# A change to a kernel

A Trainium2 kernel in raw Bass. Each change is traced through the code before it is run; then its result is given, and at the end why.

## The inputs

From the reference program:

~~~python
D_MODEL = 1024
BATCH = 1
SEQ = 1024
DEPTH = 2
DEC_BATCH = 8
DEC_SEQ = 8
PAST_LEN = 1024
PAGE_SIZE = 128
HEAD_DIM = 64
BLK = 128
DILATED = ((128, 1), (512, 4), (2048, 16))
N_DIL = len(DILATED)
H_A = D_MODEL // (2 * HEAD_DIM)
D_A = H_A * HEAD_DIM
QKV_A = N_DIL * 3 * D_A
D_B = D_MODEL // 2
GROUP_CH = 16
G_B = D_B // GROUP_CH
N_STATE = 64
H_C = D_MODEL // HEAD_DIM
KV_C = H_C // 4
WIN_C = 128
D_FF = 4 * D_MODEL
D_PLE = 256
N_AB = (DEPTH + 1) // 2
N_C = DEPTH // 2
RMS_EPS = 1e-6
NEG_INF = -1e30
kernel_name = 'hybrid_dilated_s5_sinkswa_decoder_step'
~~~

The reference program's inputs, by name, type and shape:

~~~text
x_prompt: float32 [1, 1024, 1024]
x_sample: float32 [8, 8, 1024]
cache_a1_kv: float32 [1, 8, 2, 128, 8, 64]
cache_a2_kv: float32 [1, 8, 2, 512, 8, 64]
cache_a3_kv: float32 [1, 8, 2, 1024, 8, 64]
state_b_re: float32 [1, 8, 32, 64]
state_b_im: float32 [1, 8, 32, 64]
cache_c_kv: float32 [1, 8, 2, 128, 4, 64]
p_prompt: float32 [2, 1, 1024, 256]
p_sample: float32 [2, 8, 8, 256]
w_in_ab: float32 [1, 1024, 5120]
w_out_ab: float32 [1, 1024, 1024]
ssm_a_re: float32 [1, 32, 64]
ssm_a_im: float32 [1, 32, 64]
ssm_log_dt: float32 [1, 32]
ssm_b_re: float32 [1, 32, 64, 16]
ssm_b_im: float32 [1, 32, 64, 16]
ssm_c_re: float32 [1, 32, 16, 64]
ssm_c_im: float32 [1, 32, 16, 64]
ssm_d: float32 [1, 512]
w_glu: float32 [1, 512, 512]
b_glu: float32 [1, 512]
w_in_c: float32 [1, 1024, 1536]
sinks_c: float32 [1, 16]
w_out_c: float32 [1, 1024, 1024]
g_pre_mix: float32 [2, 1024]
g_post_mix: float32 [2, 1024]
g_pre_ffn: float32 [2, 1024]
g_post_ffn: float32 [2, 1024]
g_ple: float32 [2, 1024]
w_ff1: float32 [2, 1024, 4096]
w_ff2: float32 [2, 4096, 1024]
w_ple: float32 [2, 256, 1024]
w_ple_gate: float32 [2, 1024, 1024]
~~~

## The kernel

This version passes the check below. Parts that the changes do not touch are left out, as marked.

~~~python
from contextlib import ExitStack, contextmanager
import concourse.bass as bass
from concourse import mybir
from concourse.alu_op_type import AluOpType as ALU
F32 = mybir.dt.float32
F32R = mybir.dt.float32r
ACT = mybir.ActivationFunctionType
AX = mybir.AxisListType.X
P = 128
D_MODEL = 1024
KC = D_MODEL // P
HEAD_DIM = 64
# ... lines 13 to 15 left out
NB, NS = 8, 8
SAMPLE = NB * NS
SEQ = 1024
# ... lines 19 to 23 left out
SEEN = (128, 512, 512)
# ... lines 25 to 33 left out
L_BLK, N_BLK = 8, SEQ // 8
# ... lines 35 to 52 left out
class Count:
    def __init__(self, sem):
        self.sem, self.base, self.extra = sem, 0, 0
# ... lines 56 to 58 left out
    def add(self, n=1):
        self.extra += n
        return self.at
@contextmanager
def turns(eng, n, per):
# ... lines 64 to 68 left out
    for c, k in per.items():
        assert c.extra == k, (c.sem, c.extra, k)
        c.base, c.extra = start[c] + n * k, 0
def build(nc, a):
    x_keep = nc.dram_tensor("x_keep", (P, KC, T), F32).ap()
    og = nc.dram_tensor("og", (3, SEQ, ROW), F32).ap()
    qk_keep = nc.dram_tensor("qk_keep", (P, 3, 8, SAMPLE), F32).ap()
    v_keep = nc.dram_tensor("v_keep", (SAMPLE, 3, 512), F32).ap()
    v_turn = nc.dram_tensor("v_turn", (SEQ, 512), F32).ap()
    u_turn = nc.dram_tensor("u_turn", (SAMPLE + SEQ, 512), F32).ap()
    s5_ca = nc.dram_tensor("s5_ca", (P, 2 * ST * 9 * 16), F32).ap()
# ... lines 80 to 85 stand in the diff
        def region(name, cols, *stages):
            made = []
            for stage in stages:
                with ExitStack() as s:
                    for n, c, dt in stage:
                        made.append(s.enter_context(nc.sbuf_tensor(n, [P, c], dt)))
# ... lines 92 to 96 left out
        def sem(name):
            return ctx.enter_context(nc.semaphore(name))
# ... lines 99 to 105 left out
        (_, tmp, rs, sq2, rst, side_lo, _, side_hi, q_st, sm, pr, pt, o_st, stat, vs_new, ks_new, sstat, og_in, c_w, ca_e, t_e, xt3, t_tab, h0, st_o, sx,
         ktc_sb, vc_in, cm_sb) = region(
# ... lines 108 to 112 left out
            [("vs_new", 3 * 512, F32), ("ks_new", 12 * SAMPLE, F32), ("sstat", 16, F32), ("og_in", 2 * 3 * ROW, F32), ("c_w", 128, F32)],
            [("ca_e", 2 * ST * 9 * 16, F32)],
            [("t_e", 2 * ST * N_BLK, F32), ("xt3", 1024, F32)],
            [("t_tab", 2 * ST * N_BLK, F32), ("h0", 2 * ST * NB, F32), ("st_o", 2 * ST + 2 * ST * NB, F32),
             ("sx", 4 * ST * NB, F32)],
            [("ktc_sb", 2048, F32), ("vc_in", 2048, F32), ("cm_sb", NB * SKC, F32)])
        (_, hid_hi0, hid_hi1, hid_lo0, hid_lo1, gate_hi, xd, v_sb, sc, ep, bc, bb, _, xt012, mix_in, ca, ub,
         kc_sb, vc_sb, qc_st, on_c) = region(
# ... lines 121 to 128 left out
            [("ca", 2 * ST * 9 * 16, F32), ("ub", L_BLK * 512, F32)],
            [("kc_sb", 2 * T, F32), ("vc_sb", 9 * 256, F32), ("qc_st", 2048, F32), ("on_c", 1024, F32)])
        hid_hi, hid_lo = (hid_hi0, hid_hi1), (hid_lo0, hid_lo1)
        (xa, z_hi, z_lo, sp_t, qb, qs, so, c_acc, bt, _, x12, _, bm_e, d_mat, _, b_mat,
         cs_s, cs_t, ocs, cstat) = region(
            "xa", KC * T,
            [("z_hi", 4 * T, F32R), ("z_lo", 4 * T, F32R)],
            [("sp_t", 12 * P, F32), ("qb", 768, F32), ("qs", 12 * SAMPLE, F32), ("so", 256, F32), ("c_acc", 1024, F32)],
            [("bt", 4096, F32), ("e3", 32, F32), ("x12", 2 * 2304, F32)],
            [("e4", 4128, F32), ("bm_e", 4096, F32)],
            [("d_mat", 4096, F32), ("e6", 512, F32), ("b_mat", 4096, F32)],
            [("cs_s", NB * SKC, F32), ("cs_t", 2048, F32), ("ocs", 512, F32), ("cstat", 64, F32)])
        (_, h_hi, h_lo, xd_late, ple, kt_sb0, kt_sb1, va, s_sb, sm_sb, hv, ut, rx, ys, ubs, _, zb_) = region(
# ... lines 142 to 146 left out
            [("hv", 2 * ST * S5_COLS, F32), ("ut", 32 * (N_BLK + NB), F32), ("rx", 4 * 1024, F32), ("ys", 512, F32),
             ("ubs", L_BLK * 512, F32)],
            [("e5", 12 * T, F32), ("zb", 4 * T, F32)])
        kt_sb = (kt_sb0, kt_sb1)
        psum = ctx.enter_context(nc.psum_tensor("psum", [P, 8, 512], F32))
        raw_in, hi_made, split, slot_done = sem("raw_in"), sem("hi_made"), sem("split"), sem("slot_done")
        full, free = sem("full"), (sem("free0"), sem("free1"))
        const_in = sem("const_in")
        x_half, x_in, x_out, x_made = sem("x_half"), sem("x_in"), sem("x_out"), sem("x_made")
        sq_made, sq_used, sums_read, inv_made = sem("sq_made"), sem("sq_used"), sem("sums_read"), sem("inv_made")
        tail_mm, tail_sq, tail_out, sig_made, kc_used, rst_mm = (
            sem(n) for n in ("tail_mm", "tail_sq", "tail_out", "sig_made", "kc_used", "rst_mm"))
        part_made, part_added, whole_sum = sem("part_made"), sem("part_added"), sem("whole_sum")
        scaled, hi_act, lo_made = sem("scaled"), sem("hi_act"), sem("lo_made")
        dve_own, act_own = sem("dve_own"), sem("act_own")
        q_ready, s_mm, s_masked, max_made, exp_made = (sem(n) for n in ("q_ready", "s_mm", "s_masked", "max_made", "exp_made"))
        pt_mm, pt_taken, pv_mm, o_made, o_out = (sem(n) for n in ("pt_mm", "pt_taken", "pv_mm", "o_made", "o_out"))
# ... lines 164 to 170 stand in the diff
        ssm_in, vec_act, u_out, ca_made, bt_made, bt_mm, b_evict, k_mm, k_evict, k_made, t_made, ca_parked, b_parked, k_parked, t_parked = (
            sem(n) for n in ("ssm_in", "vec_act", "u_out", "ca_made", "bt_made", "bt_mm", "b_evict", "k_mm", "k_evict",
                             "k_made", "t_made", "ca_parked", "b_parked", "k_parked", "t_parked"))
        kz_in, ub_in, bm_in, ubs_in, t_in, h0_in, d_in, ca_in, ys_out, ys_in = (
            sem(n) for n in ("kz_in", "ub_in", "bm_in", "ubs_in", "t_in", "h0_in", "d_in", "ca_in", "ys_out", "ys_in"))
        ut_mm, ut_act, ut_dve, v_mm, v_taken, ys_mm, ys_taken, hp_made, y_mm, y_taken, turn_mm, state_out = (
            sem(n) for n in ("ut_mm", "ut_act", "ut_dve", "v_mm", "v_taken", "ys_mm", "ys_taken", "hp_made", "y_mm",
                             "y_taken", "turn_mm", "state_out"))
        w_dif, w_exp, comb_made, so_made, mix_back, mix_high, mix_low = (
            sem(n) for n in ("w_dif", "w_exp", "comb_made", "so_made", "mix_back", "mix_high", "mix_low"))
        mix_out = (sem("mix_out0"), sem("mix_out1"))
        og_loaded = (sem("og_loaded0"), sem("og_loaded1"))
        def tiles(t, n):
            return t[:, :].rearrange("p (n c) -> p n c", n=n)
        XA, XD, TMP = tiles(xa, KC), tiles(xd, KC), tiles(tmp, 2)
# ... lines 186 to 195 left out
        TE, TT = (t[:, :].rearrange("p (c j b) -> p c j b", c=2, j=ST) for t in (t_e, t_tab))
        BM = b_mat[:, :].rearrange("p (c j k) -> p c j k", c=2, j=ST)
        DM = tiles(d_mat, 32)
        UB, UBS, YT = (t[:, :].rearrange("p (s f) -> p s f", s=L_BLK) for t in (ub, ubs, ub))
        UT, H0 = tiles(ut, 32), h0[:, :].rearrange("p (c j n) -> p c j n", c=2, j=ST)
        HV = hv[:, :].rearrange("p (c j n) -> p c j n", c=2, j=ST)
        V_CHUNKS = [(8 * z + j, n) for z in range(2) for j, n in ((0, 3), (3, 3), (6, 2))]
        V, VC, KCT = tiles(v_sb, 9), tiles(vc_sb, 9), tiles(kc_sb, 2)
# ... lines 204 to 208 left out
        def prompt_cols(g, i):
            if g == 0:
                return lambda x: x[:, :, bass.ds(SAMPLE + i * P, P)]
            if g == 1:
                return lambda x: x[:, :, bass.ds(SAMPLE + i[1] * 512 + i[0], P, 4)]
            return lambda x: x[:, :, bass.ds(SAMPLE + i, P, 8)]
# ... lines 215 to 222 left out
        def over_tiles(eng, g, per_tile, tile):
# ... lines 224 to 231 left out
            else:
# ... lines 233 to 236 left out
                first = 2 - g // 2
# ... lines 238 to 240 left out
        class Units:
            def __init__(self):
                self.full, self.done, self.free = Count(full), Count(slot_done), (Count(free[0]), Count(free[1]))
            def wait(self, eng, last):
                c = self.done if last else self.full
                eng.wait_ge(c.sem, c.add())
# ... lines 247 to 264 left out
        def _(sp):
            spl, stored, units = Count(split), Count(out_done), Units()
            made, oout, keeps = Count(o_made), Count(o_out), Count(kept)
            xin, xout, xm = Count(x_in), Count(x_out), Count(x_made)
            fed = [0]
            def feed(slot, first=False):
                if not first:
                    sp.wait_ge(split, spl.add())
                src = a["wall"][bass.ds(slot, 1), :, :].rearrange("a p n -> p (a n)")
                sp.dma_start(w_raw[:, :], src).then_inc(raw_in, 16)
            def feed_to(end):
                n = end - fed[0]
                if not fed[0]:
                    feed(0, first=True)
                    n, fed[0] = n - 1, 1
                if n > 0:
                    with turns(sp, n, {spl: 1}) as i:
                        feed(i + fed[0])
                fed[0] = end
            def store(dst, src):
                sp.dma_start(dst, src).then_inc(out_done, 16)
# ... lines 286 to 296 left out
            sp.dma_start(s5_k[:, :, 0:7 * 16], a["s5_zero"]).then_inc(kz_in, 16)
            feed_to(4)
            def load_keys(n, b):
                o = 0
                for g in range(3):
                    c = 4 * SEEN[g]
                    src = a["kt"][g].rearrange("n p (j r) -> n p j r", j=4)[bass.ds(n, 1), :, :, 0:SEEN[g]]
# ... lines 304 to 313 stand in the diff
                    for h in range(2):
                        src = a["v"][2].rearrange("n (i s) c -> s n i c", s=16)[2 * c + h, bass.ds(n, 1), :, :]
                        sp.dma_start(vb[64 * h:64 * h + 64, 512 * (5 + c):512 * (6 + c)],
                                     src.rearrange("n i c -> (n i) c")).then_inc(v_in[b], 16)
            def load_mask(z):
                sp.dma_start(sm_sb[:, :], a["smask"][bass.ds(z, 1), :, :].rearrange("z p c -> p (z c)")).then_inc(mask_in, 16)
            units.skip(4, 4)
            units.all_free(sp)
            sp.dma_start(u_turn[SAMPLE:SAMPLE + SEQ, :].rearrange("(t p) c -> p t c", p=P), V[:, 0:8, :]).then_inc(u_out, 16)
            sp.dma_start(u_turn[0:SAMPLE, :], V[0:SAMPLE, 8, :]).then_inc(u_out, 16)
            for g in range(3):
                first = W_QKV + 6 * g
                feed_to(first + 4)
                units.skip(4, 4)
                units.all_free(sp)
                w = min(ROWS[g], SEQ)
                if g:
                    sp.dma_start(v_turn.rearrange("(t p) c -> p t c", p=P), V[:, 0:8, :]).then_inc(v_out, 16)
                store(a["ovp"][g].rearrange("(t p) c -> p t c", p=P), V[:, 8 - w // P:8, :])
                store(a["ovs_new"][g], V[0:SAMPLE, 8, :])
                sp.dma_start(v_keep[:, g, :], V[0:SAMPLE, 8, :]).then_inc(kept, 16)
                feed_to(first + 5)
                if g:
                    sp.wait_ge(v_out, 16 * g)
                    sp.wait_ge(out_done, stored.at)
                    if g == 1:
                        for h in range(2):
                            sp.dma_start(V[:, h:8:2, :], v_turn.rearrange("(h n r) c -> h n r c", h=2, r=4)[h])\
                                .then_inc(v_turned, 16)
                    else:
                        sp.dma_start(V[:, 0:8, :], v_turn.rearrange("(n r) c -> n r c", r=8)).then_inc(v_turned, 16)
# ... lines 345 to 351 stand in the diff
                    sp.dma_start(s5_k[:, :, 7 * 16:15 * 16], bt[0:16, :].rearrange("p (g k) -> p g k", g=32)).then_inc(k_parked, 16)
# ... lines 353 to 358 stand in the diff
                store(a["okp"][g], XA[:, 4:8, PADS - w:PADS])
                store(a["oks_new"][g], XA[:, 4:8, 0:SAMPLE])
                sp.dma_start(qk_keep[:, g, :, :], XA[:, :, 0:SAMPLE]).then_inc(kept, 16)
                keeps.add(32)
                feed_to(first + 9)
                def tile(i, nk, before, after, g=g):
                    sp.wait_ge(o_made, made.add())
                    row = og[g]
                    if g == 0:
                        sp.dma_start(row[bass.ds(i * P, P), :], o_st[:, 0:ROW]).then_inc(o_out, 16)
                        oout.add(16)
                    elif g == 1:
                        dst = row.rearrange("(h n r) c -> h r n c", h=2, r=4)[i[1], bass.ds(i[0], 1), :, :]
                        sp.dma_start(dst.rearrange("r n c -> (r n) c"), o_st[:, 0:ROW]).then_inc(o_out, 16)
                        oout.add(16)
                    else:
                        dst = row.rearrange("(n r) c -> r n c", r=8)[bass.ds(i, 1), :, :]
                        sp.dma_start(dst.rearrange("r n c -> (r n) c"), o_st[:, 0:ROW]).then_inc(o_out, 16)
                        oout.add(16)
                if g < 2:
                    over_tiles(sp, g, {made: 1, oout: 16}, tile)
                else:
                    for t in range(8):
# ... lines 382 to 398 stand in the diff
                for b in range(2):
                    sp.wait_ge(ss_mm, smm.add())
                    load_keys(z * 2 + b, b)
                sp.wait_ge(ss_masked, masked.add())
                load_mask(z)
            def next_values(z):
                for b in range(2):
                    sp.wait_ge(kv_used, used.add())
                    load_values(z * 2 + b, b)
            def load_outputs(t):
                sp.dma_start(tiles(og_in, 2)[:, t % 2, :].rearrange("p (g c) -> p g c", g=3),
                             og[:, P * t:P * t + P, :].rearrange("g p c -> p g c")).then_inc(og_loaded[t % 2], 16)
            def mixed(t):
                sp.wait_ge(comb_made, t + 1)
# ... lines 413 to 418 stand in the diff
            for z in range(4):
                if z < 2:
# ... lines 421 to 448 stand in the diff
            sp.wait_ge(ys_out, 16)
            sp.dma_start(ys[0:SAMPLE, :], ys_turn.rearrange("n (s c) -> (n s) c", s=NS)).then_inc(ys_in, 16)
            sp.wait_ge(state_out, 1)
# ... lines 452 to 456 left out
            for layer in range(2):
# ... lines 458 to 466 left out
                feed_to(W_OUT[layer] + 7)
# ... lines 468 to 470 left out
                def copy_batch(n, layer=layer):
                    s = bass.ds(n, 1)
                    for g in ((2,) if layer == 0 else (0, 1)):
                        r = ROWS[g]
                        src = a["kt"][g].rearrange("n p (j r) -> n p j r", j=4)
                        store(a["oks"][g][s], src[s] if g == 2 else src[s, :, :, NS:r])
                        store(a["ovs"][g][s, 0:r - NS, :], a["v"][g][s, NS:r, :])
                    if layer == 1:
                        store(a["okc_s"][s, :, :, 0:ROWS_C - NS],
                              a["ktc"].rearrange("n p (j r) -> n p j r", j=2)[s, :, :, NS:ROWS_C])
                        store(a["ovc_s"][s, 0:ROWS_C - NS, :], a["vc"][s, NS:ROWS_C, :])
# ... lines 482 to 489 left out
                feed_to(W_PLE[layer])
# ... lines 491 to 495 left out
                if layer == 0:
# ... lines 497 to 511 left out
                    sp.dma_start(ktc_sb[:, :].rearrange("p (n c) -> p n c", n=NB), a["ktc"].rearrange("n p c -> p n c")).then_inc(sx_in, 16)
                    sp.dma_start(vc_in[:, :].rearrange("p (n c) -> p n c", n=NB), a["vc"].rearrange("n p c -> p n c")).then_inc(sx_in, 16)
                    sp.dma_start(cm_sb[:, :], a["cmask"]).then_inc(sx_in, 16)
# ... lines 515 to 522 left out
            sp.wait_ge(o_out, oout.at)
# ... lines 524 to 548 left out
        def _(pe):
# ... lines 550 to 580 left out
            def part_of_unit(slot, m, kc, c, XH, XL):
                WH, WL = halves(slot, KC)
# ... lines 583 to 622 left out
            def features(slot, XH, XL, kcs=KC, n_units=2, done=1, arriving=False, after={}, kcs_used=False):
                WH, WL = halves(slot, kcs)
                for m in range(n_units):
# ... lines 626 to 629 left out
                    for kc in range(kcs):
                        if arriving and m == 0:
                            pe.wait_ge(lo_made, lo.add())
                        for w, x in ((WH, XH), (WL, XH), (WH, XL)):
                            first, last = kc == 0 and w is WH and x is XH, kc == kcs - 1 and x is XL
# ... lines 635 to 647 left out
            def values(slot, XT=HH, XT_LO=HL, arriving=False):
                WH, WL = halves(slot, KC)
                for n, tt in enumerate(((0, 1, 2), (3, 4, 5), (6, 7), (8,))):
# ... lines 651 to 654 left out
                    def part_of(c, kc):
                        XH, XL = tokens[c](XT), tokens[c](XT_LO)
# ... lines 657 to 762 left out
            for g in range(3):
# ... lines 764 to 785 left out
                                                   CAE[rows, c, 4 * r + k, 0:8, :], start=c == 0, stop=c == 1)
                        mm.then_inc(k_mm, 1)
                slot_pairs(2, W_QKV + 6 * g + 2, HH, HL)
                u.all_free(pe)
# ... lines 790 to 796 stand in the diff
            qbm, kin, vin, ssm_, sse, stt_, spt_ = Count(qb_made), [Count(s) for s in k_in], [Count(s) for s in v_in], Count(ss_masked), Count(ss_norm), Count(st_taken), Count(spv_taken)
            som = Count(so_made)
            def pair_scores():
                for b in range(2):
# ... lines 801 to 807 left out
                for n in range(6):
                    g = n % 3
                    bank, first, width = (0, P + 64 * g, 64) if n < 3 else (g, 0, SEEN[g])
                    for b in range(2):
                        for j in range(4):
                            keys = KSN[:, 4 * g + j, :] if n < 3 else KK[g][b][:, j, :]
                            mm = pe.matmul(psum[32 * j:32 * j + 32, bank, first:first + width], QB[:, g, b, 32 * j:32 * j + 32], keys,
# ... lines 815 to 817 left out
            def pair_turned():
# ... lines 819 to 823 left out
                    pe.transpose(out, s_sb[:, o:o + P], ident[:, :])
                for g in range(3):
                    mm = pe.transpose(psum[0:64, 3, g * P:g * P + P], s_sb[:, P + 64 * g:P + 64 * g + 64], ident[:, :])
                mm.then_inc(st_mm, 1)
# ... lines 828 to 833 stand in the diff
                    for n in range(12):
                        rows = slice(0, 64 if n < 3 else P)
                        for j in range(4):
                            v = VSN[0:64, n, j * P:(j + 1) * P] if n < 3 else vb[:, n - 3, j * P:(j + 1) * P]
                            mm = pe.matmul(psum[32 * j:32 * j + 32, 6, b * P:b * P + P], PT[rows, n, 32 * j:32 * j + 32], v,
                                           start=n == 0, stop=n == 11)
                    mm.then_inc(kv_used, 1)
                pe.wait_ge(so_made, som.add())
                for b in range(2):
                    mm = pe.transpose(psum[:, 6, 256 + b * P:256 + b * P + P], so[:, b * P:b * P + P], ident[:, :])
                mm.then_inc(spv_mm, 1)
            pair_scores()
            for z in range(3):
                pair_turned()
                pair_scores()
# ... lines 849 to 855 stand in the diff
                    pe.wait_ge((ut_act, ut_dve)[r % 2], (r - 4) // 2 + 1)
# ... lines 857 to 863 stand in the diff
            pe.wait_ge(bm_in, 16)
# ... lines 865 to 870 stand in the diff
                    for c in range(2):
                        for h in range(2):
                            mm = pe.matmul(psum[64 * h:64 * h + 64, 2 * (i % 4) + c, j * (N_BLK + NB):(j + 1) * (N_BLK + NB)],
                                           BM[:, c, j0 + j, 64 * h:64 * h + 64], UT[:, 2 * (j0 + j) + h, :], start=True, stop=True)
                mm.then_inc(v_mm, 1)
            def block_outputs(r, bank, rows_out, cols, states):
                for k in range(4):
                    j = 4 * r + k
                    for h in range(2):
                        pe.matmul(psum[0:rows_out, bank + h, k * P:k * P + P], UT[:, 2 * j + h, cols], DM[:, 2 * j + h, :],
                                  start=True, stop=False)
                    for c in range(2):
                        for h in range(2):
                            rows = slice(64 * h, 64 * h + 64)
# ... lines 885 to 891 stand in the diff
                if r == 0:
                    pe.wait_ge(v_taken, 8)
                if r >= 2:
                    pe.wait_ge(ys_taken, 2 * (r - 1))
                block_outputs(r, 4 + 2 * (r % 2), NB, slice(N_BLK, N_BLK + NB), lambda c, j: H0[:, c, j, :]).then_inc(ys_mm, 1)
            for z in range(2):
# ... lines 898 to 909 left out
                for r in (2 * z, 2 * z + 1):
                    pe.wait_ge(y_taken, 2 * (r + 1))
                    for k in range(L_BLK):
# ... lines 913 to 930 left out
            for layer in range(2):
                if layer == 1:
# ... lines 933 to 940 left out
                    for t in range(9):
                        first = 0 if t == 8 else SAMPLE + t * P
                        mm = pe.transpose(psum[:, 6, 8 * t:8 * t + 8], rs[0:8, first:first + P], ident[0:8, 0:8])
                    mm.then_inc(rst_mm, 1)
                    slot_pairs(1, W_QC + 2, HL, HH)
                    slot_ready()
                    features(W_KC, HL, HH)
                    slot_ready()
# ... lines 949 to 955 stand in the diff
                    for n in range(NB):
                        o = (n % 2) * SKC
                        for out, keys in ((psum[:, n // 2, o:o + P], [KS[:, n, j] for j in range(2)]),
                                          (psum[:, n // 2, o + P:o + SKC], [KCT[:, j, 0:SAMPLE] for j in range(2)])):
# ... lines 960 to 1017 left out
        def _(act):
# ... lines 1019 to 1025 left out
            def log_of(dst, src):
                act.activation(dst, src, ACT.Ln, bias=param[:, C_EPS:C_EPS + 1]).then_inc(sums_read, 1)
                rd.add()
            def inverse_root(dst):
                act.wait_ge(sums_read, rd.at)
                act.activation(dst, dst, ACT.Exp, scale=-0.5).then_inc(inv_made, 1)
# ... lines 1032 to 1042 left out
            parts, wholes, squr = Count(part_added), Count(whole_sum), Count(sq_used)
            def high(dst, src, ready, n):
                act.wait_ge(ready, n)
                act.activation(dst, src, ACT.Copy).then_inc(hi_act, 1)
# ... lines 1047 to 1050 left out
            def take(dst, m, last, func=ACT.Copy, **kw):
                u.wait(act, last)
                act.activation(chunked(dst), UNIT[m % 2], func, **kw).then_inc(free[m % 2], 1)
# ... lines 1054 to 1058 left out
            def take_values(buf, cols):
                for n, (t, k) in enumerate(((0, 3), (3, 3), (6, 2), (8, 1))):
# ... lines 1061 to 1063 left out
                    act.activation(buf[rows, t:t + k, cols], psum[rows, 3 * s:3 * s + k, 0:256], ACT.Copy).then_inc(free[s], 1)
                    u.free[s].add()
            def attend(g, heads):
# ... lines 1067 to 1076 left out
                def tile(i, nk, before, after):
# ... lines 1078 to 1089 left out
                    def turned_out(k, nk):
# ... lines 1091 to 1093 left out
                        act.activation(pt[:, o:o + 512].rearrange("p (h c) -> p h c", h=2)[:, :, 0:nk * P],
                                       psum[:, 2 + k % 2, :].rearrange("p (h c) -> p h c", h=2)[:, :, 0:nk * P],
                                       ACT.Copy).then_inc(pt_taken, 1)
# ... lines 1097 to 1143 left out
            for k in range(2):
                take_values(V, slice(256 * k, 256 * k + 256))
            act.wait_ge(lo_made, lo.at)
            for g in range(3):
# ... lines 1148 to 1150 left out
                else:
                    act.wait_ge(u_out, 32)
                for k in range(2):
                    take_values(V, slice(256 * k, 256 * k + 256))
                if g == 0:
                    for r in range(8):
                        act.wait_ge(bt_mm, r + 1)
                        act.activation(bm_e[:, 512 * r:512 * r + 512], psum[:, 6 + r % 2, :], ACT.Copy).then_inc(b_evict, 1)
                    act.wait_ge(b_parked, 16)
                    act.wait_ge(k_parked, 16)
# ... lines 1161 to 1165 left out
            smx, stm, kvu = Count(ss_max), Count(st_mm), Count(kv_used)
# ... lines 1167 to 1170 left out
            def pair_probs_turned():
                act.wait_ge(st_mm, stm.add())
                act.wait_ge(kv_used, kvu.at)
                act.activation(PT[0:64, 0:3, :], psum[0:64, 3, 0:384].rearrange("p (g c) -> p g c", g=3), ACT.Copy)
                act.activation(PT[:, 3:11, :], psum[:, 4:6, :].rearrange("p b (n c) -> p (b n) c", c=P), ACT.Copy)
                act.activation(PT[:, 11, :], psum[:, 3, 384:512], ACT.Copy).then_inc(st_taken, 1)
            pair_exp()
            for z in range(4):
# ... lines 1179 to 1189 stand in the diff
            act.wait_ge(ut_mm, 9)
            act.activation(UT[:, :, N_BLK:], psum[:, 4, 0:32 * NB].rearrange("p (g b) -> p g b", g=32), ACT.Copy).then_inc(ut_act, 1)
            act.wait_ge(zeroed, 2)
            for i, (j0, n) in enumerate(V_CHUNKS):
                act.wait_ge(v_mm, i + 1)
                for c in range(2):
                    act.activation(HV[:, c, j0:j0 + n, 1:], psum[:, 2 * (i % 4) + c, 0:n * (N_BLK + NB)].rearrange("p (j b) -> p j b", j=n),
                                   ACT.Copy).then_inc(v_taken, 1)
            def groups(t, r, h):
                return t[:, :, r * P:(r + 1) * P].rearrange("p s (k h c) -> p h k s c", k=4, h=2)[:, h]
            for r in range(4):
                act.wait_ge(ys_mm, r + 1)
                for h in range(2):
                    act.activation(groups(UBS, r, h)[0:NB], psum[0:NB, 4 + 2 * (r % 2) + h, :].rearrange("p (k s c) -> p k s c", k=4, s=NS),
                                   ACT.Copy).then_inc(ys_taken, 1)
            for z in range(2):
                for r in (2 * z, 2 * z + 1):
                    act.wait_ge(y_mm, r + 1)
                    for h in range(2):
                        act.activation(groups(YT, r, h), psum[:, 2 * r + h, :].rearrange("p (k s c) -> p k s c", k=4, s=L_BLK),
                                       ACT.Copy).then_inc(y_taken, 1)
# ... lines 1211 to 1215 left out
                for r in (2 * z, 2 * z + 1):
                    act.wait_ge(turn_mm, r + 2)
                    act.activation(ZB[:, r, SAMPLE:PADS].rearrange("p (b s) -> p s b", s=L_BLK),
# ... lines 1219 to 1225 left out
            high(HH[:, 0:4, 0:SAMPLE], tiles(oas, 4), spv_taken, 4)
            lo.add()
            for m in range(4):
# ... lines 1229 to 1233 left out
                for b in range(2):
                    act.wait_ge(turned, n_turn.add())
                    act.activation(HH[:, 0:4, SAMPLE + (2 * m + b) * P:SAMPLE + (2 * m + b + 1) * P],
                                   psum[:, 6 + b, :].rearrange("p (k c) -> p k c", c=P), ACT.Copy).then_inc(mix_high, 1)
            high(HH[:, 7, :], TMP[:, 1, :], scaled, scl.add())
            lo.add(4)
            for layer in range(2):
                if layer == 1:
                    act.wait_ge(rst_mm, 1)
                    act.activation(rst[:, :], psum[:, 6, 0:72].rearrange("p (t k) -> p t k", k=8)[:, :, 0], ACT.Copy).then_inc(act_own, 1)
# ... lines 1244 to 1265 left out
                    act.activation(PTC[0:64, 8:16, :], psum[0:64, 6:8, :].rearrange("p b (n c) -> p (b n) c", c=P),
                                   ACT.Copy).then_inc(st_taken, 1)
# ... lines 1268 to 1277 left out
                def tail_taken(c):
                    kc, cols = cut(c * KC)
                    if c == 0:
                        act.wait_ge(part_added, parts.at)
# ... lines 1282 to 1296 left out
                def high_of(X, kind, i):
                    kc, cols = cut(i)
                    act.wait_ge(x_made, xm.add())
                    act.activation(X[:, kc, cols], XA[:, kc, cols], ACT.Copy, scale=G[:, layer, kind, kc:kc + 1]).then_inc(hi_act, 1)
# ... lines 1301 to 1369 left out
                for m in range(8):
# ... lines 1371 to 1374 left out
                    if layer == 0:
                        late(part_added, parts.add() - 1)
                        act.activation(sq7, XA[:, m, :], ACT.Square).then_inc(part_made, 1)
                        act.activation(HL[:, m, :], XA[:, m, :], ACT.Copy, scale=G[:, 1, 0, m:m + 1]).then_inc(hi_act, 1)
# ... lines 1379 to 1383 left out
        def _(dve):
# ... lines 1385 to 1397 left out
            def low(dst, src, high_):
                dve.wait_ge(hi_act, hi.add())
                dve.tensor_tensor(dst, src, high_.bitcast(F32), ALU.subtract).then_inc(lo_made, 1)
# ... lines 1401 to 1415 left out
            def normalise(layer, kind):
                inverse()
                first = lo.at
                for kc in range(KC + 1):
                    if kc < KC:
                        if kc >= 2:
                            dve.wait_ge(lo_made, first + kc - 1)
# ... lines 1423 to 1470 left out
            def attend(g, heads):
# ... lines 1472 to 1483 left out
                def outputs():
                    dve.wait_ge(pv_mm, n_pv.add(steps))
                    inv = stat[:, 64:64 + heads].unsqueeze(2).broadcast_to([P, heads, HEAD_DIM])
                    if heads == H_A:
                        dst, n = o_st[:, 0:512], n_out.add(16)
                    else:
                        late(turned, n_turn.at)
                        n_turn.add()
                        dst = on_c[:, :]
# ... lines 1493 to 1667 left out
            dve.wait_ge(ca_parked, 16)
# ... lines 1669 to 1677 left out
            dve.wait_ge(t_parked, 16)
            dve.memset(QST, 0.0).then_inc(zeroed, 1)
            u.skip(4, 4)
            for g in range(3):
                u.skip(2, 2, 2, 2, 4, 4)
# ... lines 1683 to 1691 stand in the diff
                for b in range(2):
                    for par in range(2):
                        rows = slice(64 * par, 64 * par + 64)
                        out = QB[rows][:, :, b, :, 16 * b + 8 * par:16 * b + 8 * par + 8]
                        ins = dve.tensor_scalar(out, QSF[rows, :, :, bass.ds(z * 16 + b * 8, 8)], HEAD_DIM ** -0.5, None, ALU.mult)
                    ins.then_inc(qb_made, 1)
                    ssm_.add()
            def pair_softmax():
                dve.wait_ge(ss_mm, ssm_.at)
                dve.wait_ge(mask_in, mi.add(16))
# ... lines 1702 to 1711 left out
            def pair_taken(z):
                dve.wait_ge(spv_mm, spv.add())
                for par in range(2):
                    rows = slice(64 * par, 64 * par + 64)
                    for b in range(2):
                        at = 16 * b + 8 * par
                        src = psum[rows, 6, 256 + b * P:256 + b * P + P].rearrange("p (j c) -> p j c", j=4)[:, :, at:at + 8]
                        ins = copy(OAS[rows, :, z * 16 + b * 8:z * 16 + b * 8 + 8], src)
                        if not (par and b):
                            step(ins)
                ins.then_inc(spv_taken, 1)
# ... lines 1723 to 1762 left out
            dve.wait_ge(t_in, 16)
# ... lines 1764 to 1786 left out
            dve.wait_ge(h0_in, 16)
# ... lines 1788 to 1817 left out
            for layer in range(2):
                if layer == 1:
# ... lines 1820 to 1840 left out
                    for j in range(2):
                        for o in range(2):
                            for par in range(2):
                                src = XA[64 * par:64 * par + 64, 4 * j + 2 * o:4 * j + 2 * o + 2, 0:SAMPLE]
# ... lines 1845 to 1863 left out
                    O = psum[:, 0:2, :].rearrange("p b (n c) -> p (b n) c", n=4)
                    for j in range(2):
                        for o in range(2):
                            for par in range(2):
                                src = O[64 * o:64 * o + 64, :, j * 64 + o * 32 + par * 8:j * 64 + o * 32 + 32]
# ... lines 1869 to 1874 left out
                    ins.then_inc(spv_taken, 1)
# ... lines 1876 to 1943 left out
def _layouts(i):
# ... lines 1945 to 2018 left out
    h0 = [states(f(k)[0].transpose(1, 2, 0)) for k in ("state_b_re", "state_b_im")]
# ... lines 2020 to 2084 left out
~~~

## The check

Each version is built for the chip and then run in the instruction-level simulator with its race detector on. The run must end, and the outputs must be finite and agree with the reference within bounds. A version can fail by a data race, a semaphore race, a deadlock, NaN or inf, wrong values, a read of memory that it has not written, or a refusal by the build. The simulator fills memory that was never written with NaN and refuses most reads of bytes that still belong to an earlier tile. The race detector takes semaphore waits and drains, with what follows from them, as order. Queue order serves between TensorE's matmuls and transposes, except in the row-tile case below; on another engine it does not order a compute instruction's write after an earlier compute instruction's read, whatever the distance. It also counts as data races, when nothing orders them, two engines on one PSUM bank and 32-partition quadrant, reads included; two matmuls from different row tiles of one tiling mode into one bank and quadrant; and two Pool instructions in which different Q7 cores both read or both write the same 16 partitions, the cores being counted from each operand's start partition. A wait on an engine's compute instruction covers its earlier compute instructions. Most reads of SBUF or PSUM bytes last written under another tensor's name are refused, padding included.

## Change 1, to the kernel above

~~~diff
--- before.py
+++ after.py
@@ -80,6 +80,8 @@
     s5_b = nc.dram_tensor("s5_b", (P, 2 * ST * P), F32).ap()
     s5_t = nc.dram_tensor("s5_t", (P, 2 * ST * N_BLK), F32).ap()
     s5_k = nc.dram_tensor("s5_k", (16, 32, 15 * 16), F32).ap()
+    s5_d = nc.dram_tensor("s5_d", (P, 32, P), F32).ap()
+    us_turn = nc.dram_tensor("us_turn", (NB, NS * 512), F32).ap()
     mix = nc.dram_tensor("mix", (SEQ, 512), F32).ap()
     ys_turn = nc.dram_tensor("ys_turn", (NB, NS * 512), F32).ap()
     with ExitStack() as ctx:
@@ -164,7 +166,8 @@
         turned, zeroed = sem("turned"), sem("zeroed")
         ss_max, vec_arg = sem("ss_max"), sem("vec_arg")
         out_done, kept, v_out, v_turned = sem("out_done"), sem("kept"), sem("v_out"), sem("v_turned")
-        sx_in, kv_used, mask_in = sem("sx_in"), sem("kv_used"), sem("mask_in")
+        sx_in, vs_in, kv_used, mask_in = sem("sx_in"), sem("vs_in"), sem("kv_used"), sem("mask_in")
+        d_spread, us_spread = sem("d_spread"), sem("us_spread")
         k_in, v_in = (sem("k_in0"), sem("k_in1")), (sem("v_in0"), sem("v_in1"))
         qb_made, ss_mm, ss_masked, ss_exp, ss_norm = (sem(n) for n in ("qb_made", "ss_mm", "ss_masked", "ss_exp", "ss_norm"))
         st_mm, st_taken, spv_mm, spv_taken = (sem(n) for n in ("st_mm", "st_taken", "spv_mm", "spv_taken"))
@@ -304,10 +307,11 @@
                     sp.dma_start(kt_sb[b][:, o:o + c].rearrange("p (j r) -> p j r", j=4), src.rearrange("n p j r -> (n p) j r"))\
                         .then_inc(k_in[b], 16)
                     o += c
-            def load_values(n, b):
+            def load_values(n, b, parts=range(4)):
                 vb = (va, v_sb)[b]
-                sp.dma_start(vb[:, 0:512], a["v"][0][bass.ds(n, 1), :, :].rearrange("n p c -> p (n c)")).then_inc(v_in[b], 16)
-                for c in range(4):
+                if 0 in parts:
+                    sp.dma_start(vb[:, 0:512], a["v"][0][bass.ds(n, 1), :, :].rearrange("n p c -> p (n c)")).then_inc(v_in[b], 16)
+                for c in parts:
                     sp.dma_start(vb[:, 512 * (1 + c):512 * (2 + c)],
                                  a["v"][1][bass.ds(n, 1), P * c:P * c + P, :].rearrange("n p c -> p (n c)"))\
                         .then_inc(v_in[b], 16)
@@ -345,7 +349,6 @@
                 if g == 0:
                     sp.wait_ge(ca_made, 1)
                     sp.dma_start(s5_ca, ca_e[:, :]).then_inc(ca_parked, 16)
-                    feed_to(first + 6)
                     sp.wait_ge(b_evict, 8)
                     sp.dma_start(s5_b, bm_e[:, :]).then_inc(b_parked, 16)
                     sp.wait_ge(k_made, 1)
@@ -353,6 +356,20 @@
                     feed_to(first + 7)
                     sp.wait_ge(t_made, 1)
                     sp.dma_start(s5_t, t_e[:, :]).then_inc(t_parked, 16)
+                elif g == 1:
+                    sp.wait_ge(k_parked, 16)
+                    sp.wait_ge(kz_in, 16)
+                    for k in range(L_BLK):
+                        sp.dma_start(s5_d[16 * k:16 * k + 16, :, :], s5_k[:, :, 16 * k:16 * k + P]).then_inc(d_spread, 16)
+                        if k in (2, 5):
+                            feed_to(first + 6 + k // 3)
+                    sp.wait_ge(u_out, 32)
+                    sp.wait_ge(t_parked, 16)
+                    for k in range(L_BLK):
+                        src = u_turn[SAMPLE:SAMPLE + SEQ, :].rearrange("(b s) c -> s b c", s=L_BLK)[L_BLK - 1 - k]
+                        sp.dma_start(UB[:, k, :], src).then_inc(ub_in, 16)
+                        src = u_turn[0:SAMPLE, :].rearrange("(n s) c -> s n c", s=NS)[NS - 1 - k]
+                        sp.dma_start(us_turn.rearrange("n (s c) -> s n c", s=L_BLK)[k], src).then_inc(us_spread, 16)
                 units.skip(2, 2, 2, 2)
                 feed_to(first + 8)
                 units.all_free(sp)
@@ -382,17 +399,17 @@
                         tile(t, 1, None, None)
                         if t in (0, 2):
                             load_keys(t // 2, t // 2)
-                        elif t == 4:
+                        elif t == 3:
                             load_mask(0)
-                            load_values(0, 0)
+                        elif t >= 4 and t < 6:
+                            load_values(0, 0, (range(2), range(2, 4))[t - 4])
                 sp.wait_ge(out_done, stored.at)
             sp.wait_ge(kept, keeps.at)
-            sp.wait_ge(o_out, oout.at)
             sp.wait_ge(pv_mm, N_A_STEPS)
             sp.dma_start(tiles(qs, 3).rearrange("p g (j t) -> p g j t", j=4), qk_keep[:, :, 0:4, :]).then_inc(sx_in, 16)
             sp.dma_start(tiles(ks_new, 3).rearrange("p g (j t) -> p g j t", j=4),
                          qk_keep[:, :, 4:8, :]).then_inc(sx_in, 16)
-            sp.dma_start(vs_new[0:SAMPLE, :], v_keep.rearrange("t g c -> t (g c)")).then_inc(sx_in, 16)
+            sp.dma_start(vs_new[0:SAMPLE, :], v_keep.rearrange("t g c -> t (g c)")).then_inc(vs_in, 16)
             used, smm, masked = Count(kv_used), Count(ss_mm), Count(ss_masked)
             load_values(1, 1)
             def next_keys(z):
@@ -413,6 +430,7 @@
                 sp.dma_start(mix[P * t:P * t + P, :], c_acc[:, t % 2 * 512:t % 2 * 512 + 512]).then_inc(mix_out[t % 2], 16)
                 if t < 6:
                     load_outputs(t + 2)
+            sp.wait_ge(o_out, oout.at)
             load_outputs(0)
             load_outputs(1)
             next_keys(1)
@@ -421,28 +439,23 @@
                     next_keys(z + 2)
                 if z < 3:
                     next_values(z + 1)
+                else:
+                    sp.wait_ge(b_parked, 16)
+                    sp.dma_start(b_mat[:, :], s5_b).then_inc(bm_in, 16)
                 mixed(2 * z)
                 mixed(2 * z + 1)
-            sp.wait_ge(u_out, 32)
-            for parked in (ca_parked, b_parked, k_parked, t_parked):
-                sp.wait_ge(parked, 16)
-            sp.wait_ge(kz_in, 16)
-            for k in range(L_BLK):
-                src = u_turn[SAMPLE:SAMPLE + SEQ, :].rearrange("(b s) c -> s b c", s=L_BLK)[L_BLK - 1 - k]
-                sp.dma_start(UB[:, k, :], src).then_inc(ub_in, 16)
-            sp.dma_start(b_mat[:, :], s5_b).then_inc(bm_in, 16)
+            sp.wait_ge(ca_parked, 16)
             sp.wait_ge(kv_used, 8)
             sp.wait_ge(ss_norm, 4)
+            sp.wait_ge(us_spread, 16 * L_BLK)
+            sp.dma_start(ubs[0:NB, :], us_turn).then_inc(ubs_in, 16)
+            sp.dma_start(t_tab[:, :], s5_t).then_inc(t_in, 16)
+            sp.dma_start(h0[:, :], a["h0"]).then_inc(h0_in, 16)
             sp.wait_ge(spv_taken, 4)
             sp.wait_ge(mix_out[0], 64)
             sp.wait_ge(mix_out[1], 64)
-            for k in range(L_BLK):
-                src = u_turn[0:SAMPLE, :].rearrange("(n s) c -> s n c", s=NS)[NS - 1 - k]
-                sp.dma_start(UBS[0:NB, k, :], src).then_inc(ubs_in, 16)
-            sp.dma_start(t_tab[:, :], s5_t).then_inc(t_in, 16)
-            sp.dma_start(h0[:, :], a["h0"]).then_inc(h0_in, 16)
-            for k in range(L_BLK):
-                sp.dma_start(DM[16 * k:16 * k + 16, :, :], s5_k[:, :, 16 * k:16 * k + P]).then_inc(d_in, 16)
+            sp.wait_ge(d_spread, 16 * L_BLK)
+            sp.dma_start(d_mat[:, :], s5_d.rearrange("p g k -> p (g k)")).then_inc(d_in, 16)
             sp.dma_start(ca[:, :], s5_ca).then_inc(ca_in, 16)
             sp.wait_ge(ys_taken, 8)
             sp.dma_start(ys_turn, ubs[0:NB, :]).then_inc(ys_out, 16)
@@ -790,7 +803,7 @@
                 if g:
                     pe.wait_ge(v_turned, (0, 32, 48)[g])
                 attend(g, H_A, XA[:, 4:8, :], V)
-            pe.wait_ge(sx_in, 48)
+            pe.wait_ge(sx_in, 32)
             pe.wait_ge(o_made, n_o.at)
             KSN, VSN = tiles(ks_new, 12), tiles(vs_new, 3)
             QB, PT = qb[:, :].rearrange("p (g b c) -> p g b c", g=3, b=2), tiles(sp_t, 12)
@@ -828,6 +841,7 @@
                 pe.wait_ge(st_taken, stt_.at)
             def pair_outputs():
                 pe.wait_ge(spv_taken, spt_.add() - 1)
+                pe.wait_ge(vs_in, 16)
                 for b in range(2):
                     pe.wait_ge(v_in[b], vin[b].add(208))
                     vb = tiles((va, v_sb)[b], 9)
@@ -849,7 +863,6 @@
                 pair_outputs()
             pair_turned()
             pair_outputs()
-            pe.wait_ge(spv_taken, 4)
             pe.wait_ge(ub_in, 16 * L_BLK)
             for r in range(8):
                 if r >= 4:
@@ -857,7 +870,7 @@
                 for q in range(4):
                     mm = pe.transpose(psum[:, r % 4, q * P:(q + 1) * P], ub[:, bass.ds(4 * r + q, P, 32)], ident[:, :])
                 mm.then_inc(ut_mm, 1)
-            pe.wait_ge(ubs_in, 16 * L_BLK)
+            pe.wait_ge(ubs_in, 16)
             for g in range(32):
                 mm = pe.transpose(psum[:, 4, g * NB:(g + 1) * NB], ubs[0:NB, bass.ds(g, P, 32)], ident[0:NB, 0:NB])
             mm.then_inc(ut_mm, 1)
@@ -865,6 +878,8 @@
             pe.wait_ge(ut_act, 5)
             pe.wait_ge(ut_dve, 4)
             for i, (j0, n) in enumerate(V_CHUNKS):
+                if i == 3:
+                    pe.wait_ge(spv_taken, 4)
                 if i >= 4:
                     pe.wait_ge(v_taken, 2 * (i - 3))
                 for j in range(n):
@@ -885,7 +900,7 @@
                             mm = pe.matmul(psum[0:rows_out, bank + h, k * P:k * P + P], states(c, j)[rows], CA[rows, c, j, 1:9, :],
                                            start=False, stop=c == 1)
                 return mm
-            pe.wait_ge(d_in, 16 * L_BLK)
+            pe.wait_ge(d_in, 16)
             pe.wait_ge(ca_in, 16)
             pe.wait_ge(h0_in, 16)
             for r in range(4):
@@ -949,7 +964,7 @@
                     values(W_VC, HL, HH)
                     u.all_free(pe)
                     attend(0, H_C, KCT, VC)
-                    pe.wait_ge(sx_in, 48 + 48)
+                    pe.wait_ge(sx_in, 32 + 48)
                     pe.wait_ge(qb_made, 9)
                     QS = qc_st[:, :].rearrange("p (n j c) -> p n j c", n=NB, j=2)
                     KS, VS = ktc_sb[:, :].rearrange("p (n j r) -> p n j r", n=NB, j=2), tiles(vc_in, NB)
@@ -1179,11 +1194,16 @@
                 pair_probs_turned()
                 if z < 3:
                     pair_exp()
-                act.wait_ge(kv_used, kvu.add(2))
-                act.activation(so[:, :], psum[:, 6, 0:256], ACT.Copy).then_inc(so_made, 1)
+                def outputs_out():
+                    act.wait_ge(kv_used, kvu.add(2))
+                    act.activation(so[:, :], psum[:, 6, 0:256], ACT.Copy).then_inc(so_made, 1)
+                if z < 3:
+                    outputs_out()
                 for b in range(2):
                     act.wait_ge(w_dif, n_sc.add())
                     act.activation(c_w[:, b * 64 + 32:b * 64 + 56], c_w[:, b * 64 + 8:b * 64 + 32], ACT.Exp).then_inc(w_exp, 1)
+                if z == 3:
+                    outputs_out()
             for r in range(0, 8, 2):
                 act.wait_ge(ut_mm, r + 1)
                 act.activation(UT[:, 4 * r:4 * r + 4, 0:N_BLK], psum[:, r % 4, :].rearrange("p (g b) -> p g b", g=4), ACT.Copy).then_inc(ut_act, 1)
@@ -1683,9 +1703,9 @@
                 attend(g, H_A)
             smk, mi, ssm_, sse, spv, stt_ = (Count(ss_masked), Count(mask_in), Count(ss_mm), Count(ss_exp), Count(spv_mm), Count(st_mm))
             QSF, QB = qs[:, :].rearrange("p (g j t) -> p g j t", g=3, j=4), qb[:, :].rearrange("p (g b j c) -> p g b j c", g=3, b=2, j=4)
-            dve.wait_ge(sx_in, 48)
             dve.wait_ge(pv_mm, N_A_STEPS)
             step(dve.memset(qb[:, :], 0.0))
+            dve.wait_ge(sx_in, 32)
             OAS = tiles(oas, 4)
             def pair_queries(z):
                 late(ss_mm, ssm_.at)
~~~

### Trace

1. Hunks in order.
- DRAM scratch `s5_d` and `us_turn`; semaphores `vs_in`, `d_spread`, `us_spread`.
- `load_values` gains `parts`.
- g == 0 loses `feed_to(first + 6)`.
- g == 1 gains eight `s5_k` to `s5_d` copies, eight `UB` loads, eight `us_turn` copies and two feeds.
- The g == 2 prefetch is respaced over t = 3, 4, 5.
- `wait_ge(o_out, ...)` moves behind `load_values(1, 1)` and the three `*_keep` loads; `vs_new` now counts on `vs_in`.
- `b_mat` loads at z == 3.
- `ubs`, `t_tab`, `h0` load before `spv_taken` and `mix_out`; `d_mat` is one load.
- PE: `sx_in` 32, `vs_in`, `ubs_in` 16, `d_in` 16, late `sx_in` 80; `spv_taken, 4` moves to V chunk 3.
- ACT: at z == 3 `so` is made after the two `w_exp`.
- DVE: the `qb` memset now precedes the `sx_in` wait.

2. `load_values`. Is 208 still reached? One `v[0]` load, then per c one `v[1]` load and two `v[2]` loads: 1 + 4·3 = 13, and 13·16 = 208. Split, `range(2)` holds 0 and gives 1 + 6, and `range(2, 4)` gives 6. The total is 13. `load_values(1, 1)` uses all parts. Closed.

3. `s5_d`. For k = 0 the source columns are 0..128, for k = 3 they are 48..176, for k = 7 they are 112..240, and 15·16 = 240, in bounds. Destination rows 16k..16k+16 fill 128 rows. Columns 0..112 come with `kz_in` 16, columns 112..240 with `k_parked` 16, and both are waited on. The reader waits `d_spread` 128, all eight copies. `d_in` is then one increment of 16, which PE waits for. Closed.

4. `us_turn`. Block k of each row takes `NS-1-k`, as `UBS[0:NB, k, :]` did. `us_spread` 128 precedes the load of `ubs[0:NB, :]`, which is [8, 4096] on both sides. PE reads only `ubs[0:NB]`. `ubs_in` 16 matches one DMA. Closed.

5. Early `UB`. `ca` is 2·16·9·16 = 4608 columns and `ub` 4096, 8704 together, so with the stage packed from its start `ub` begins at 4608. `v_sb` has 9·512 = 4608 columns. Could `ub` lie on live attention data? The attention buffers `q_st`, `sm`, `pr`, `pt`, `o_st`, `stat` are in the first region, not this one. The S5 scratch `sc`, `ep`, `bc`, `bb`, `xt012` precedes the parked tables, and `t_parked` 16 with `k_parked` 16 precedes the loads. The exact stages are left out; nothing printed writes these bytes between g == 1 and the transposes, which wait `ub_in` 128.

6. Feeds. With g == 0 the feed to `first + 6` now occurs inside `feed_to(first + 7)`, after `b_evict` and `k_made`. Would those need slot first+5? PE issues the `bt` and `k` work before `slot_pairs(2, W_QKV + 6 * g + 2, ...)`, so slot first+5 does not stand ahead of it on PE. The splitting engine's order is left out. In g == 1, k = 2 feeds to first+6 and k = 5 to first+7, so the end marks rise. No cycle is shown.

7. `o_out` moved. `vs_new` (1536) and `ks_new` (768) take the first 2304 columns of their stage. Does a pending store of `o_st` overlap them? `o_st` stands after `q_st`, `sm`, `pr`, `pt`, whose widths are left out; four buffers before it make an overlap unlikely. The DRAM read of `og` by `load_outputs(0)` still follows the full `o_out` wait.

8. `b_mat` at z == 3. In its stage it starts at 4096 + 512 = 4608. `sp_t` 1536, `qb` 768, `qs` 768, `so` 256, `c_acc` 1024 end at 4352, so there is no overlap. `b_parked` 16 covers the DRAM data. `d_mat` at 0..4096 does overlap them, and it retains `kv_used` 8, `spv_taken` 4 and both `mix_out` 64. Closed.

9. `ubs`, `t_tab`, `h0` early. `kv_used` 8 covers PE's reads of `va`, `s_sb`, `vs_new` and `ks_new`; `ss_norm` 4 covers the softmax; `mixed(7)` waited `comb_made` 8 for `og_in`. `t_tab` with `h0` ends at 4352, while `c_w` begins behind `og_in`, at 2320 + 6·ROW. With ROW at least 512 that is past 5392. Closed.

10. PE banks. Transposes r = 0..7 use banks 0..3 and the small ones bank 4. Score banks 0..2 were read before the probabilities existed; bank 3 and banks 4, 5 are covered by `wait_ge(st_taken, stt_.at)`. Bank 6 is read by ACT into `so` and by DVE in `pair_taken`. Chunk i uses `2 * (i % 4) + c`: i = 0 banks 0, 1; i = 2 banks 4, 5; i = 3 banks 6, 7. The new wait is at i == 3. Closed by that wait.

11. ACT at z == 3: `w_dif` twice, then `kv_used` 8, then `so_made`. If DVE ran `pair_taken(3)` before its differences for t = 6, 7, then DVE would wait `spv_mm`, PE `so_made` and ACT `w_dif`. The DVE loop, lines 1723 to 1762, is left out, so this stays possible but unsupported.

12. The DVE memset. Before, `dve.wait_ge(sx_in, 48)` preceded `step(dve.memset(qb[:, :], 0.0))`. SP issued the `sx_in` loads only after `sp.wait_ge(kept, keeps.at)`. Now only `dve.wait_ge(pv_mm, N_A_STEPS)` precedes the memset. Which bytes? `qb` is at columns 1536..2304 of the `xa` region, after `sp_t` = 12·128. `XA` has tiles of T = 1092 columns (8·1092 = 8736); tile 2 begins at 2184, inside `qb`.

13. Who reads tile 2? For g == 2 SP issues `sp.dma_start(qk_keep[:, g, :, :], XA[:, :, 0:SAMPLE]).then_inc(kept, 16)`. It reads columns 2184..2248, all within the memset. Is that DMA complete by `pv_mm`? Its only signal is `kept`. After the g == 2 load the printed wait for it is SP's, after all eight tiles. The printed DVE tail of the loop is `attend(g, H_A)` and then the new sequence. PE's `pv_mm` tells of Q, K, V and probabilities; no printed line shows that it also tells of a DMA that merely reads `XA`.

14. Could later DMAs on SP supply the order, for instance DVE's waits on `o_out`? The Trainium skill's DMA page says completion is not FIFO per issuing engine, and that the ordering available is the completion semaphore. So an `o_out` wait does not imply `kept`. `oks_new` reads only tiles 4..8, from 4368 up, clear of `qb`. A wait on the last `kept` inside left-out DVE `attend` lines would close the matter; no printed line has one. Step 7 stands: its loads are issued after the `kept` wait, unlike the memset.

15. Weighing. The counts, bank moves and table loads close. The strongest finding is the memset of `qb` over `XA[:, 2, 0:64]` while the `qk_keep` DMA of g == 2 may still read it, with nothing printed between them. It comes before the z loop, hence before the possible cycle of step 11. The forecast is a data race, with some doubt left for the hidden lines of `attend`.

Verdict before the run: it fails with a data race (chance of passing: 36 in 100).

### Result

The version passed the check. It also gave the right result on a Trainium2 chip.

## Why change 1 passed

A near version failed with a semaphore race:

~~~text
SemaphoreRace: Activation (I-13949) waits for semaphore $168 u_out >= 32, which can be met by SP (I-79) (incremented it to 16), SP (I-80) (incremented it to 32) and also by SP (I-83) (incremented it to 80), SP (I-84) (incremented it to 96): on hardware the wait may pass after either.
~~~

From that version to this one:

~~~diff
--- before.py
+++ after.py
@@ -82,4 +82,5 @@
     s5_k = nc.dram_tensor("s5_k", (16, 32, 15 * 16), F32).ap()
     s5_d = nc.dram_tensor("s5_d", (P, 32, P), F32).ap()
+    us_turn = nc.dram_tensor("us_turn", (NB, NS * 512), F32).ap()
     mix = nc.dram_tensor("mix", (SEQ, 512), F32).ap()
     ys_turn = nc.dram_tensor("ys_turn", (NB, NS * 512), F32).ap()
@@ -166,5 +167,6 @@
         ss_max, vec_arg = sem("ss_max"), sem("vec_arg")
         out_done, kept, v_out, v_turned = sem("out_done"), sem("kept"), sem("v_out"), sem("v_turned")
-        sx_in, vs_in, kv_used, mask_in, d_spread = sem("sx_in"), sem("vs_in"), sem("kv_used"), sem("mask_in"), sem("d_spread")
+        sx_in, vs_in, kv_used, mask_in = sem("sx_in"), sem("vs_in"), sem("kv_used"), sem("mask_in")
+        d_spread, us_spread = sem("d_spread"), sem("us_spread")
         k_in, v_in = (sem("k_in0"), sem("k_in1")), (sem("v_in0"), sem("v_in1"))
         qb_made, ss_mm, ss_masked, ss_exp, ss_norm = (sem(n) for n in ("qb_made", "ss_mm", "ss_masked", "ss_exp", "ss_norm"))
@@ -322,9 +324,6 @@
             units.skip(4, 4)
             units.all_free(sp)
-            for s in range(L_BLK):
-                dst = u_turn[SAMPLE:SAMPLE + SEQ, :].rearrange("(t b s) c -> s b t c", t=8, s=L_BLK)[L_BLK - 1 - s]
-                sp.dma_start(dst, V[s:P:L_BLK, 0:8, :]).then_inc(u_out, 16)
-                dst = u_turn[0:SAMPLE, :].rearrange("(b s) c -> s b c", s=NS)[NS - 1 - s]
-                sp.dma_start(dst, V[s:SAMPLE:NS, 8, :]).then_inc(u_out, 16)
+            sp.dma_start(u_turn[SAMPLE:SAMPLE + SEQ, :].rearrange("(t p) c -> p t c", p=P), V[:, 0:8, :]).then_inc(u_out, 16)
+            sp.dma_start(u_turn[0:SAMPLE, :], V[0:SAMPLE, 8, :]).then_inc(u_out, 16)
             for g in range(3):
                 first = W_QKV + 6 * g
@@ -365,7 +364,11 @@
                         if k in (2, 5):
                             feed_to(first + 6 + k // 3)
-                    sp.wait_ge(u_out, 32 * L_BLK)
+                    sp.wait_ge(u_out, 32)
                     sp.wait_ge(t_parked, 16)
-                    sp.dma_start(ub[:, :], u_turn[SAMPLE:SAMPLE + SEQ, :].rearrange("(b s) c -> b (s c)", s=L_BLK)).then_inc(ub_in, 16)
+                    for k in range(L_BLK):
+                        src = u_turn[SAMPLE:SAMPLE + SEQ, :].rearrange("(b s) c -> s b c", s=L_BLK)[L_BLK - 1 - k]
+                        sp.dma_start(UB[:, k, :], src).then_inc(ub_in, 16)
+                        src = u_turn[0:SAMPLE, :].rearrange("(n s) c -> s n c", s=NS)[NS - 1 - k]
+                        sp.dma_start(us_turn.rearrange("n (s c) -> s n c", s=L_BLK)[k], src).then_inc(us_spread, 16)
                 units.skip(2, 2, 2, 2)
                 feed_to(first + 8)
@@ -445,5 +448,6 @@
             sp.wait_ge(kv_used, 8)
             sp.wait_ge(ss_norm, 4)
-            sp.dma_start(ubs[0:NB, :], u_turn[0:SAMPLE, :].rearrange("(b s) c -> b (s c)", s=NS)).then_inc(ubs_in, 16)
+            sp.wait_ge(us_spread, 16 * L_BLK)
+            sp.dma_start(ubs[0:NB, :], us_turn).then_inc(ubs_in, 16)
             sp.dma_start(t_tab[:, :], s5_t).then_inc(t_in, 16)
             sp.dma_start(h0[:, :], a["h0"]).then_inc(h0_in, 16)
@@ -860,5 +864,5 @@
             pair_turned()
             pair_outputs()
-            pe.wait_ge(ub_in, 16)
+            pe.wait_ge(ub_in, 16 * L_BLK)
             for r in range(8):
                 if r >= 4:
~~~

The easiest break is the handoff of `V`. Both `u_turn` stores read `V`, and ACT refills it in g == 0 only after `act.wait_ge(u_out, 32)`. This version issues exactly two `u_out` DMAs, one of the prompt rows and one of the sample rows, so 32 can only mean that both are complete.

The near version did the reordering in the stores: two per `s` over `L_BLK` = 8, hence 16 increments and a total of 256. SP's wait became `32 * L_BLK`, but ACT's 32 stayed. The message names I-79 and I-80 reaching 32, and I-83 and I-84 reaching 80 and 96, as able to meet it. ACT could then overwrite `V` under unfinished stores. The rule comes from the message; the Trainium skill's DMA page agrees that in-flight DMAs sharing a semaphore can fill a lower count early.

Here the reordering is on the read side: eight `UB` loads on `ub_in`, and eight copies into `us_turn` on their own `us_spread`, waited at `16 * L_BLK` before one load of `ubs`.

For the `qb` memset, a likely order is DVE's `o_out` count (`n_out.add(16)`) for g == 2 tiles, whose 128-row stores follow the `qk_keep` copy; no message names this pair.

The trace in hindsight. The forecast was wrong. Step 14 went wrong: "So an `o_out` wait does not imply `kept`." It took the Trainium skill's warning about a later k = 1 DMA as covering every pair. The same DMA page says that when a later descriptor in one queue of an engine completes, an earlier one has finished reading. Both `sp.dma_start(qk_keep[:, g, :, :], XA[:, :, 0:SAMPLE])` and the later `o_st[:, 0:ROW]` stores span 128 rows, so each uses 16 engines. A full `o_out` count of a g == 2 tile therefore implies that the copy has read.

No step visited `act.wait_ge(u_out, 32)` beside the two `u_out` stores, the place the near run broke. Step 7 rested on "unlikely", and step 6 on "No cycle is shown"; neither is a closure.

To carry over. When a DMA is split or its reordering moved, recount every engine's waits on its semaphore, not only the issuer's. Before denying order between two DMAs on one queue, compare their engine counts: a later 16-engine completion covers earlier reads on all 16.
